# A change to a kernel

A Trainium2 kernel in raw Bass. Each change is traced through the code before it is run; then its result is given, and at the end why.

## The inputs

From the reference program:

~~~python
D_MODEL = 1024
BATCH = 1
SEQ = 256
DEPTH = 1
GLA_HEADS = 4
GLA_DK = D_MODEL // 16
GLA_DV = D_MODEL // 8
GLA_LOWRANK = 16
GLA_TAU = 16.0
GLA_CHUNK = 64
MOBA_HEADS = 4
MOBA_DH = 128
MOBA_BLOCK = 256
MOBA_TOPK = 3
MOBA_QCHUNK = 32
NUM_BUCKETS = 32
MAX_DISTANCE = 128
MAX_EXACT = NUM_BUCKETS // 2
D_FF = 2816
FFN_RES = 0.5
EPS = 1e-6
N_MOD = 9
GLA_QK_W = GLA_HEADS * GLA_DK
GLA_V_W = GLA_HEADS * GLA_DV
MOBA_W = MOBA_HEADS * MOBA_DH
IN_SIZES = (GLA_QK_W, GLA_QK_W, GLA_V_W, GLA_LOWRANK, GLA_V_W, MOBA_W, MOBA_W, MOBA_W, D_MODEL, D_MODEL)
IN_WIDTH = sum(IN_SIZES)
GDN_HEADS = 4
GDN_HEAD_DIM = 128
MLSTM_HEADS = 4
MLSTM_HEAD_DIM = 128
GDN_W = GDN_HEADS * GDN_HEAD_DIM
MLSTM_W = MLSTM_HEADS * MLSTM_HEAD_DIM
CONV_WIDTH = 4
GDN_CHUNK = 64
MLSTM_CHUNK = 64
PROJ_SIZES = (3 * GDN_W, GDN_W, GDN_HEADS, GDN_HEADS,
              2 * MLSTM_W, MLSTM_W, MLSTM_W, MLSTM_HEADS, MLSTM_HEADS)
PROJ_DIM = sum(PROJ_SIZES)
MEM_TOKENS = 256
XA_HEADS = 4
def setup_inputs(seed=0):
    out = dict(first_inputs(seed))
    for name, value in second_inputs(seed + 1).items():
        if name != "x":
            out[name + "_2"] = value
    return out
def setup_inputs(seed=0):
    import zlib
    import numpy as np
    out = dict(_drawn_inputs(seed))
    spreads = {}
    factors = {'b_ada': 4.973,
     'norm_ff1': 5.728,
     'norm_mix': 3.671,
     'b_gla_lr': 7.547,
     'gla_norm': 7.993,
     'rel_bias': 2.795,
     'norm_ff2': 5.901,
     'norm_mix_w_2': 6.364,
     'gdn_norm_w_2': 64.886,
     'mlstm_i_bias_2': 64.0,
     'mlstm_norm_w_2': 200.0,
     'norm_xa_w_2': 37.061,
     'norm_mem_w_2': 31.955,
     'norm_ffn_w_2': 200.0,
     'norm_final_w_2': 183.164}
    for name, (base, spread) in spreads.items():
        noise = np.random.default_rng([zlib.crc32(name.encode()), seed]).standard_normal(out[name].shape)
        drawn = base * np.exp(spread * noise) if base else spread * noise
        out[name] = __import__('jax').numpy.asarray(drawn.astype(out[name].dtype))
    for name, factor in factors.items():
        out[name] = (out[name] * factor).astype(out[name].dtype)
    return out
~~~

## The kernel

This version passes the check below. Parts that the changes do not touch are left out, as marked.

~~~python
import math
from contextlib import ExitStack
import numpy as np
import concourse.bass as bass
from concourse import mybir
F32 = mybir.dt.float32
F32R = mybir.dt.float32r
U32 = mybir.dt.uint32
ALU = mybir.AluOpType
ACT = mybir.ActivationFunctionType
AX = mybir.AxisListType.X
EPS = 1e-6
NEG = -1e30
SLOT = 1024
# ... lines 15 to 21 stand in the diff
class Queue:
    def __init__(self, eng, sem):
        self.eng, self.sem, self.n, self.seen = eng, sem, 0, {}
    def __call__(self, *tokens):
        need = {}
        stack = list(tokens)
        while stack:
# ... lines 29 to 34 left out
            sem, key, val = t
            if need.get(key, (None, 0))[1] < val:
                need[key] = (sem, val)
        for key, (sem, val) in need.items():
            if self.seen.get(key, 0) < val:
                self.eng.wait_ge(sem, val)
                self.seen[key] = val
        return self.eng
    def mark(self, ins):
        ins.then_inc(self.sem, 1)
        self.n += 1
        return (self.sem, id(self.sem), self.n)
    @property
    def last(self):
        return (self.sem, id(self.sem), self.n) if self.n else None
class DmaSem:
    def __init__(self, sem):
        self.sem, self.n = sem, 0
    def mark(self, ins):
        ins.then_inc(self.sem, 16)
        self.n += 16
        return (self.sem, id(self.sem), self.n)
# ... lines 57 to 60 left out
    def alloc(self, name, n):
        n = (n + 7) // 8 * 8
        assert name not in self.used, name
        self.free_list.sort(key=lambda x: x[0])
        for i in range(len(self.free_list)):
            a0, end, toks, j = self.free_list[i][0], self.free_list[i][0], [], i
            while j < len(self.free_list) and self.free_list[j][0] == end and end - a0 < n:
                end = self.free_list[j][1]
                toks = toks + self.free_list[j][2]
                j += 1
            if end - a0 >= n:
                last = self.free_list[j - 1]
                del self.free_list[i:j]
                if end > a0 + n:
                    self.free_list.append((a0 + n, end, last[2]))
                self.used[name] = (a0, a0 + n)
                return self.t[:, a0:a0 + n], toks
        raise MemoryError(f"{name} {n}: {sorted(self.free_list, key=lambda x: x[0])} {self.used}")
    def free(self, name, *toks):
        a, b = self.used.pop(name)
        self.free_list.append((a, b, [t for t in toks if t is not None]))
# ... lines 82 to 84 left out
    def take(self, n=1):
        for i in range(len(self.avail)):
            b = self.avail[i]
            run = [b + k for k in range(n)]
            if all(x in self.avail for x in run):
                for x in run:
                    self.avail.remove(x)
                return b, [self.tok.get(x) for x in run]
        raise MemoryError("banks")
    def ap(self, b, n=1):
        return self.ps[:, b * 512:(b + n) * 512]
    def give(self, b, n, *toks):
        for x in range(b, b + n):
            self.tok[x] = list(toks)
            self.avail.append(x)
def bc(ap, shape):
    return ap.broadcast_to(shape)
def build(nc, D, out, tap=None):
# ... lines 103 to 105 left out
def program(nc, D, out, ctx, tap):
    def sb(name, shape, dt=F32):
        return ctx.enter_context(nc.sbuf_tensor(name, shape, dt))
    def sem(name):
        return ctx.enter_context(nc.semaphore(name))
# ... lines 111 to 113 left out
    uhi = sb("uhi", [128, 2048], F32R)
    ulo = sb("ulo", [128, 2048], F32R)
    mhi = sb("mhi", [128, 2048], F32R)
    mlo = sb("mlo", [128, 2048], F32R)
    Ft = sb("Ft", [128, FSIZE])
    ps = ctx.enter_context(nc.psum_tensor("ps", [128, 4096], F32))
    V = Queue(nc.vector, sem("s_v"))
    A = Queue(nc.scalar, sem("s_a"))
    T = Queue(nc.tensor, sem("s_t"))
    P = Queue(nc.gpsimd, sem("s_p"))
    S = Queue(nc.sync, sem("s_s"))
    F = Arena(Ft, FSIZE)
    PB = Banks(ps)
    def load(name, dst, src, q=A, *toks):
        s = DmaSem(sem("d_" + name))
        return s.mark(q(*toks).dma_start(dst, src))
    cst, _ = F.alloc("cst", C_SIZE)
    t_cst = load("cst", cst[:, 0:C_SIZE], D["consts"])
    ident = cst[:, C_ID:C_ID + 128]
# ... lines 133 to 135 left out
    vec, _ = F.alloc("vec", 56)
    vecs = vec.rearrange("p (v k) -> p v k", v=7)
    t_vec = load("vec", vec, D["vecs"])
    cc, _ = F.alloc("cc", 8)
    t_cc = load("cc", cc, D["c"])
    bcol, _ = F.alloc("bcol", 72)
    t_bcol = load("bcol", bcol, D["b_ada_col"])
    bcol9 = bcol.rearrange("p (c k) -> p c k", c=9)
    ones, _ = F.alloc("ones", 128)
    t_ones = V.mark(V().memset(ones, 1.0))
    onescol = ones[:, 0:1]
    mhalf, _ = F.alloc("mhalf", 16)
    t_mhalf = P.mark(P().memset(mhalf, -0.5))
    stream = []
# ... lines 150 to 180 left out
    raw_sem = [DmaSem(sem(f"raw{i}")) for i in range(NRAW)]
    raw_free = [None] * NRAW
    loaded, prepped, freed_raw = {}, {}, set()
    spl_free = [None] * NSPL
    state = dict(load=0, prep=0, use=0, spl=0)
# ... lines 186 to 189 left out
    cact, _ = F.alloc("cact", 8)
    t_cact = A.mark(A(t_cc).activation(cact, cc, ACT.Silu))
    def pump_loads():
        while state["load"] < len(stream) and (
# ... lines 194 to 196 left out
            loaded[j] = raw_sem[s].mark(
# ... lines 198 to 203 left out
    def prep(j):
        kind = stream[j][0]
        src = raw[:, (j % NRAW) * SLOT:(j % NRAW + 1) * SLOT]
        if kind == "w":
            p = state["spl"] % NSPL
            state["spl"] += 1
            hi, lo = whi[:, p * SLOT:(p + 1) * SLOT], wlo[:, p * SLOT:(p + 1) * SLOT]
            t1 = A.mark(A(loaded[j], spl_free[p]).activation(hi, src, ACT.Copy))
            t2 = V.mark(V(loaded[j], spl_free[p], t1).tensor_tensor(lo, src, hi.bitcast(F32),
                                                                    ALU.subtract))
            spl_of[j] = (p, hi, lo, [t1, t2])
            free_raw(j, t2)
        elif kind == "ada":
            c, k = stream[j][2:]
            acc = accs[c % 2]
            if k == 0:
                assert c < 2 or c - 2 in ada_done
                t = V.mark(V(loaded[j], t_cact, acc_free[c % 2]).tensor_scalar(
                    acc, src, cact[:, 0:1], None, ALU.mult))
            else:
                t = V.mark(V(loaded[j], ada_tok[c][0]).scalar_tensor_tensor(
                    acc, src, cact[:, k:k + 1], acc, ALU.mult, ALU.add))
            ada_tok[c] = (t, k)
# ... lines 227 to 239 stand in the diff
            k = state["prep"]
            if k not in loaded:
                break
            prep(k)
            state["prep"] += 1
        assert j in spl_of, j
        return (j,) + spl_of[j]
# ... lines 247 to 250 left out
    def release(slot, tok):
        j, p = slot[0], slot[1]
        if p is None:
            free_raw(j, tok)
        else:
            spl_free[p] = tok
    pump_loads()
    modc, _ = F.alloc("modc", 72)
    modc9 = modc.rearrange("p (c k) -> p c k", c=9)
    gain, _ = F.alloc("gain", 24)
# ... lines 261 to 263 left out
        acc, ready = accs[c % 2], ada_tok[c][0]
# ... lines 265 to 305 left out
        st, junk, w, wj, toks = squares[name]
        toks[i] = A.mark(A(tok, w, wj, *toks.values()).activation(junk, src, ACT.Square, accum_out=st[:, i:i + 1]))
        return toks[i]
    def rms(src, name, src_tok):
# ... lines 310 to 313 left out
        st, junk, _, _, toks = squares.pop(name)
        F.free("junk_" + name, *toks.values())
        t = V.mark(V(*toks.values()).tensor_tensor(st[:, 4:6], st[:, 0:4:2], st[:, 1:4:2], ALU.add))
        t = V.mark(V(t).tensor_scalar(st[:, 4:6], st[:, 4:6], 1.0 / 1024, EPS, ALU.mult, ALU.add))
        t = P.mark(P(t, t_mhalf).tensor_tensor(st[:, 6:8], st[:, 4:6], mhalf[:, 0:2], ALU.pow))
        return st[:, 6:8], t
    def split_into(hi, lo, src, *toks):
# ... lines 321 to 332 stand in the diff
        for q in range(4):
            b, w = PB.take()
# ... lines 335 to 344 left out
            for k in (kk, kk + 1):
                d, oo = u[:, (k - kk) * 256:(k - kk + 1) * 256], o[:, (k - kk) * 256:(k - kk + 1) * 256]
                g1, s1 = gcol[:, k:k + 1], None if scol is None else scol[:, k:k + 1]
                if q % 2:
                    tv = V.mark(V(t, ctok, reads[1]).tensor_scalar(
                        d, oo, g1, s1, ALU.mult, ALU.bypass if s1 is None else ALU.add))
                elif s1 is None:
                    tv = A.mark(A(t, ctok, reads[0]).activation(d, oo, ACT.Copy, scale=g1))
                else:
                    tv = A.mark(A(t, ctok, reads[0]).activation(d, oo, ACT.Identity, scale=g1, bias=s1))
            ta = tv
            PB.give(b, 1, ta, tv)
            ts = split_into(hi[:, q * 512:(q + 1) * 512], lo[:, q * 512:(q + 1) * 512], u, ta, tv, war)
            reads[q % 2] = ts
            ready += [ts, ts]
        F.free("uf_" + name, *reads[0], *reads[1])
        F.free("dgr_" + name, T.last)
        F.free("rs_" + name, V.last)
        if want_row is not None:
            want_row(rs, t)
        return ready
    def col_tile(o, w_hi, w_lo, x_hi, x_lo, ready, wtok, nk=8, war=None):
        for k in range(nk):
            a, b = w_hi[:, k * 128:(k + 1) * 128], w_lo[:, k * 128:(k + 1) * 128]
            x, y = x_hi[:, k * 256:(k + 1) * 256], x_lo[:, k * 256:(k + 1) * 256]
            T(wtok, ready[k], war).matmul(o, a, x, start=(k == 0), stop=False)
            T().matmul(o, a, y, start=False, stop=False)
            m = T().matmul(o, b, x, start=False, stop=(k == nk - 1))
        return T.mark(m)
    def row_part(o, w_hi, w_lo, x_hi, x_lo, r, ks, ready, wtok, nk, war=None):
        for i, k in enumerate(ks):
            a, b = w_hi[:, i * 512:(i + 1) * 512], w_lo[:, i * 512:(i + 1) * 512]
            x = x_hi[:, k * 256 + r * 128:k * 256 + r * 128 + 128]
            y = x_lo[:, k * 256 + r * 128:k * 256 + r * 128 + 128]
            T(wtok, ready[k], war).matmul(o, x, a, start=(k == 0), stop=False)
# ... lines 380 to 387 stand in the diff
            release(s, t)
            PB.give(b, 1, evac(i, PB.ap(b)[:, 0:256], t))
            if after:
                after()
    def proj_row(x_hi, x_lo, ready, evac, n, after=None):
# ... lines 393 to 407 left out
        def f(o, t):
            return A.mark(A(t, war).activation(dst, o, ACT.Copy, scale=scale))
        return f
    h_, _ = F.alloc("h", 2048)
    h = h_.rearrange("p (r n) -> p r n", r=2)
    t_h = load("x", h, D["x"].rearrange("(r p) n -> p r n", p=128))
    h_tok = [t_h]
    def residual(g, gtok, norm):
        toks = []
        def f(i, r, o, t):
            hv = h[:, r, i * 512:(i + 1) * 512]
            if g is None:
                t = V.mark(V(t, h_tok[0]).tensor_tensor(hv, o, hv, ALU.add))
# ... lines 421 to 430 stand in the diff
        return f, toks
    def row_bc(name, n, src):
        ap, w = F.alloc(name, n)
        return ap, load(name, ap[:, 0:n], bc(src, [128, n]), P, w)
# ... lines 435 to 441 left out
            t = col_tile(PB.ap(b)[:, 0:256], sl[2], sl[3], mhi, mlo, mem_kv["ready"], sl[4], war=w)
# ... lines 443 to 467 left out
    def ffn(which, name, after):
        nonlocal m_free
        g = which
        c0 = 3 * which
        while which == 0 and len(ada_done) < 2:
            advance()
            ada_poll()
# ... lines 475 to 480 stand in the diff
            accb.append(b)
            accw.append(w)
        sg = [F.alloc(f"sg{i}", 256) for i in range(2)]
# ... lines 484 to 490 stand in the diff
            for r in range(2):
                for n in range(2):
                    o = PB.ap(accb[2 * n + r])
                    x = mhi[:, p * 256 + r * 128:p * 256 + r * 128 + 128]
                    y = mlo[:, p * 256 + r * 128:p * 256 + r * 128 + 128]
                    a, bb = s[2][:, n * 512:(n + 1) * 512], s[3][:, n * 512:(n + 1) * 512]
# ... lines 497 to 517 stand in the diff
            pfree[f % 2] = hid[f]
# ... lines 519 to 524 left out
        for i in range(2):
# ... lines 526 to 534 stand in the diff
    def tapf(name, ap, toks):
# ... lines 536 to 542 stand in the diff
            for r in range(2):
                hv = h[:, r, n * 512:(n + 1) * 512]
                toks.append(V.mark(V(t, tg).scalar_tensor_tensor(
                    hv, hv, rs[:, r:r + 1], g[:, n * 512:(n + 1) * 512], ALU.mult, ALU.mult)))
# ... lines 547 to 550 left out
        h_tok[0] = toks
# ... lines 552 to 554 left out
        st, w2 = F.alloc("hn_st" + name, 4 * n_heads)
# ... lines 556 to 566 left out
    def step(gens):
        while gens:
            g = gens.pop(0)
            try:
                next(g)
            except StopIteration:
# ... lines 573 to 622 stand in the diff
                                            pattern=[[0, 4], [-1, 128]], channel_multiplier=1))
        return b4, t3
# ... lines 625 to 628 left out
        b, wb = PB.take()
# ... lines 630 to 638 left out
        ta = A.mark(A(t, w1_).activation(e1, o, ACT.Abs))
        ta = A.mark(A(ta).activation(e1, e1, ACT.Exp, scale=-1.0))
        ta = A.mark(A(ta).activation(e1, e1, ACT.Ln, bias=1.0))
        tv = V.mark(V(t, ta, w).scalar_tensor_tensor(la, o, 0.0, e1, ALU.min, ALU.subtract))
# ... lines 643 to 647 left out
        b, wb = PB.take()
# ... lines 649 to 655 left out
        tb = A.mark(A(t, w).activation(bT, o, ACT.Copy, scale=1.0 / 16.0))
# ... lines 657 to 678 left out
        _, t_last = products(gq, gk, [st["gq_tok"], st["gk_tok"]], mask8(ident))
        yield
        half, lv = 128, -1
# ... lines 682 to 727 left out
        toks = []
# ... lines 729 to 774 left out
    def moba(st):
        mq, mk, mv, b4, bt = st["mq"], st["mk"], st["mv"], st["bias"], st["bias_tok"]
        L_, w = F.alloc("L", 1536)
        L = L_.rearrange("p (h n) -> p h n", h=4)
        tl = []
        for hh in range(4):
# ... lines 781 to 804 left out
        t1 = V.mark(V(t).tensor_tensor(L[:, :, 0:128], L[:, :, 0:128],
                                       bc(sm[:, 16:20].unsqueeze(2), [128, 4, 128]), ALU.mult))
        t2 = V.mark(V(t).tensor_tensor(L[:, :, 128:384], L[:, :, 128:384],
                                       bc(sm[:, 20:24].unsqueeze(2), [128, 4, 256]), ALU.mult))
# ... lines 809 to 812 left out
        for hh in range(4):
# ... lines 814 to 843 left out
    wlr, _ = F.alloc("wlr", 256)
    wlr_tok = load("wlr", wlr[0:16, :], D["w_gla_lr"])
    bgl, _ = F.alloc("bgl", 256)
# ... lines 847 to 850 left out
    def block1_mix():
        st = {}
# ... lines 853 to 872 stand in the diff
        def ev(i, o, t):
            d, w = (gq, wq) if i < 2 else (gk, wk)
# ... lines 875 to 881 stand in the diff
            return st["gv_tok"]
        proj_row(uhi, ulo, ready, evv, 1)
# ... lines 884 to 887 left out
        for nm in ("mq", "mk"):
# ... lines 889 to 897 left out
        proj_row(uhi, ulo, ready, evmv, 1, after=tick)
        gens.append(moba(st))
        gog, gog3, w = view("gog", 2, 512)
        gn, tg = row_bc("gn", 128, D["gla_norm"])
# ... lines 902 to 905 left out
        proj_row(uhi, ulo, ready, evg, 1, after=tick)
        st["gog"], st["gog_raw"], st["gn"], st["gn_tok"] = gog, gg, gn, tg
        sg_, w = F.alloc("sg", 4096)
        sg = sg_.rearrange("p (c n i) -> p c n i", c=2, n=8)
# ... lines 910 to 913 left out
        proj_col(uhi, ulo, ready, evs, 16, after=tick)
# ... lines 915 to 918 left out
        half = [A.mark(A(tsg).activation(sg[:, :, 4 * i:4 * i + 4, :], sg[:, :, 4 * i:4 * i + 4, :],
                                         ACT.Sigmoid)) for i in range(2)]
        pr, wp = F.alloc("pr", 1024)
        mrg, wg = F.alloc("mrg", 512)
        free = [[wp, wg], [wp, wg]]
        mready, war = [], T.last
        for n in range(8):
# ... lines 926 to 942 left out
            tm = V.mark(V(tv).tensor_tensor(mrg[:, y:y + 256], pr[:, x:x + 256], pr[:, x + 256:x + 512],
# ... lines 944 to 950 left out
        for nm in ("pr", "mrg"):
# ... lines 952 to 955 left out
        f, toks = residual(G[1], g_tok[1], "ff2")
        proj_row(mhi, mlo, mready, f, 2)
        F.free("G1", V.last)
        h_tok[0] = toks
    def stage_cols(src, toks, name, hi, lo, war):
        ready = []
        uf, wu = F.alloc("uf_" + name, 1024)
        reads = [wu, wu]
        for q in range(4):
# ... lines 965 to 973 left out
            ta = A.mark(A(t, reads[q % 2]).activation(u, o, ACT.Copy))
            PB.give(b, 1, ta)
            ts = split_into(hi[:, q * 512:(q + 1) * 512], lo[:, q * 512:(q + 1) * 512], u, ta, war)
            reads[q % 2] = ts
            ready += [ts, ts]
# ... lines 979 to 991 stand in the diff
        ln = ln_.rearrange("p (r c) -> p r c", r=2)
        sc_, w3 = F.alloc("sc16", 64)
        t = V.mark(V(t, tb, w).tensor_tensor(X, o[:, 0:32].rearrange("p (r c) -> p r c", r=2),
                                             bc(b16[:, 0:16].unsqueeze(1), [128, 2, 16]), ALU.add))
        PB.give(b, 1, t)
        ta = A.mark(A(t, w2).activation(ln_, X_, ACT.Abs))
        ta = A.mark(A(ta).activation(ln_, ln_, ACT.Exp, scale=-1.0))
        te = A.mark(A(tb).activation(b16[:, 20:24], b16[:, 16:20], ACT.Exp))
        ta = A.mark(A(ta).activation(ln_, ln_, ACT.Ln, bias=1.0))
# ... lines 1001 to 1004 left out
        t1 = V.mark(V(ta, t, w3).scalar_tensor_tensor(la, x4(0), 0.0, l4(0), ALU.max, ALU.add))
        t1 = V.mark(V(t1, te).scalar_tensor_tensor(la, la, -1.0, bc(b16[:, 20:24].unsqueeze(2),
                                                                    [128, 4, 2]), ALU.mult, ALU.mult))
        t2 = V.mark(V(t).tensor_copy(li, x4(8)))
        t3 = V.mark(V(ta).scalar_tensor_tensor(lf, x4(12), 0.0, l4(12), ALU.min, ALU.subtract))
        t4 = A.mark(A(t, w3).activation(beta, x4(4), ACT.Sigmoid))
        F.free("X16", t4, t3)
        F.free("ln16", t3)
# ... lines 1013 to 1018 stand in the diff
        gl = o[:, 8:16].rearrange("p (h r) -> p h r", r=2)
        bb = o[:, 16:24].rearrange("p (r h) -> p r h", r=2)
        T(t1, t_cst, wb).matmul(o[:, 0:8], causal, sc_[:, 0:8], start=True, stop=True)
# ... lines 1022 to 1028 left out
        tg = V.mark(V(t).tensor_copy(gc, g))
# ... lines 1030 to 1032 left out
        ta = A.mark(A(tg).activation(be, gc, ACT.Exp))
# ... lines 1034 to 1036 left out
        st.update(gc=gc, be=be, kd=kd, sj=sj, bm=bm, gc_tok=tg, be_tok=tbe, kd_tok=tkd, sj_tok=tsj,
                  bm_tok=t6)
# ... lines 1039 to 1043 left out
        def f(i, o, t):
            p, c, q = pads[i % 2][0], cv[i % 2][0], tiles[i]
            t0 = A.mark(A(t, state_["pad"][i % 2]).activation(p[:, 3:259], o, ACT.Copy))
            tc = V.mark(V(t0, wt_tok, state_["cv"][i % 2]).tensor_scalar(
                c, p[:, 3:259], wt[:, q * 4 + 3:q * 4 + 4], None, ALU.mult))
            for k in (2, 1, 0):
                tc = V.mark(V(tc).scalar_tensor_tensor(c, p[:, k:k + 256], wt[:, q * 4 + k:q * 4 + k + 1],
                                                       c, ALU.mult, ALU.add))
            state_["pad"][i % 2] = tc
            ts = A.mark(A(tc, wd).activation(dst(i), c, ACT.Silu))
            state_["cv"][i % 2] = ts
            toks.append(ts)
            return t0
# ... lines 1057 to 1062 left out
        b, wb = PB.take(2)
# ... lines 1064 to 1074 left out
        x, toks = st["gx"], st["gx_tok"]
# ... lines 1076 to 1078 left out
        b, wb = PB.take()
# ... lines 1080 to 1086 left out
        tv = V.mark(V(t, w).tensor_scalar(rn[:, 0:16], o[:, 0:16], EPS, None, ALU.add))
        PB.give(b, 1, tv)
        tv = P.mark(P(tv, t_mhalf).tensor_tensor(rn[:, 32:48], rn[:, 0:16], mhalf, ALU.pow))
        tv = V.mark(V(tv).tensor_scalar(rn[:, 32:40], rn[:, 32:40], 128.0 ** -0.5, None, ALU.mult))
# ... lines 1091 to 1108 left out
        tv = V.mark(V(t, st["gc_tok"], w).tensor_tensor(m3(DT), m3(o), b8(sc[:, 32:40]), ALU.subtract))
# ... lines 1110 to 1113 left out
        tv = V.mark(V(tv).tensor_scalar(DT, DT, 0.0, None, ALU.min))
# ... lines 1115 to 1122 left out
        for dst, ww, rhs, rt, mask in ((at, w, kb, tk, levels[:, 7, :]), (qk, w2, q, tn[0], causal)):
# ... lines 1124 to 1141 left out
        t0 = P.mark(P(w1_, t_cst).tensor_copy(m3(tm), mask8f(ident)))
        t1 = P.mark(P(w2_, t_cst).tensor_copy(m3(tt), mask8f(ident)))
# ... lines 1144 to 1185 left out
        for nm in ("gat", "al0", "al1", "gy", "tm"):
# ... lines 1187 to 1190 left out
        b, wb = PB.take(2)
# ... lines 1192 to 1200 left out
        b, wb = PB.take(2)
# ... lines 1202 to 1212 left out
        b, wb = PB.take()
        for hh in range(4):
# ... lines 1215 to 1221 left out
        b, wb = PB.take()
        for hh in range(4):
# ... lines 1224 to 1230 left out
        b, wb = PB.take()
        for hh in range(4):
# ... lines 1233 to 1238 left out
        b, wb = PB.take()
        for hh in range(4):
# ... lines 1241 to 1247 left out
        b, wb = PB.take()
        for hh in range(4):
# ... lines 1250 to 1257 left out
        b, wb = PB.take()
        for hh in range(4):
# ... lines 1260 to 1266 left out
        for nm in ("gqk", "qd", "tt", "kbe", "kdr", "vb", "vn", "wT", "s1"):
# ... lines 1268 to 1270 left out
    def mlstm(st):
        x, toks, mv, mvt = st["mx"], st["mx_tok"], st["mlv"], st["mlv_tok"]
# ... lines 1273 to 1280 left out
        for hh in range(4):
# ... lines 1282 to 1287 left out
        E = E_.rearrange("p (h n) -> p h n", h=4)
        te = []
        for hh in range(4):
# ... lines 1291 to 1301 left out
        for hh in range(4):
# ... lines 1303 to 1341 left out
        t1 = V.mark(V(t, st["bm_tok"], w).tensor_tensor(r4(dn[:, 0:8]), r4(od[:, 8:16]), st["bm"],
                                                        ALU.add))
        ta = A.mark(A(t1).activation(dn[:, 8:16], dn[:, 0:8], ACT.Exp, scale=-1.0))
        t2 = A.mark(A(t, t1).activation(dn[:, 16:24], od[:, 0:8], ACT.Abs))
        PB.give(bd, 1, t2)
        t2 = V.mark(V(t2, ta).tensor_tensor(dn[:, 16:24], dn[:, 16:24], dn[:, 8:16], ALU.max))
        t2 = V.mark(V(t2).reciprocal(dn[:, 24:32], dn[:, 16:24]))
        mo, w = F.alloc("mh", 1024)
        res = []
        for r in range(2):
            b, tb = bn[r]
            tr = V.mark(V(t2, tb, w).tensor_tensor(
                mo[:, r * 512:(r + 1) * 512].rearrange("p (h d) -> p h d", h=4),
                PB.ap(b).rearrange("p (h d) -> p h d", h=4), b8(dn[:, 24 + 4 * r:28 + 4 * r], 4), ALU.mult))
            PB.give(b, 1, tr)
# ... lines 1357 to 1375 stand in the diff
        def tick():
            step(gens)
# ... lines 1378 to 1385 left out
        proj_row(uhi, ulo, ready, evz, 1, after=tick)
# ... lines 1387 to 1391 left out
        proj_col(uhi, ulo, ready, f, 8, after=tick)
        done()
        F.free("convw", V.last)
        _, mlv, w3 = view("mlv", 2, 512)
# ... lines 1396 to 1400 left out
        proj_row(uhi, ulo, ready, evv, 1, after=tick)
# ... lines 1402 to 1407 left out
        proj_row(uhi, ulo, ready, evo, 1, after=tick)
        F.free("mln", *mg)
        gens.append(mlstm(st))
        for _ in memory_kv():
# ... lines 1412 to 1420 left out
        toks = []
# ... lines 1422 to 1426 left out
        for nm in ("go", "mh", "gz", "mo", "sc16", "bm16"):
            F.free(nm, *toks)
        mready = stage_cols(mix, toks, "mixed", mhi, mlo, T.last)
        F.free("mixed", T.last)
# ... lines 1431 to 1436 stand in the diff
        q_, q, w = view("xq", 8, 256)
        tq = []
        def ev(i, o, t):
            tq.append(copy_evac(q[:, i, :], 1.0, w)(o, t))
            return tq[-1]
# ... lines 1442 to 1448 left out
        war = T.last
        hs = {}
        def scores(hh):
            b, wb = PB.take()
            o = PB.ap(b)
            for r in range(2):
                for d in range(2):
                    m = T(tq[2 * hh + d], mem_kv["tok"], wb).matmul(
                        o[:, r * 256:(r + 1) * 256], q[:, 2 * hh + d, r * 128:(r + 1) * 128],
                        kT[:, 2 * hh + d, :], start=(d == 0), stop=(d == 1))
            t = T.mark(m)
            o3 = o.rearrange("p (r n) -> p r n", r=2)
            c = 2 * hh
            t1 = V.mark(V(t, wsm).tensor_reduce(sm[:, c:c + 2], o3, AX, ALU.max))
            t1 = V.mark(V(t1).tensor_scalar(sm[:, c:c + 2], sm[:, c:c + 2], -1.0 / 16.0, None, ALU.mult))
            for r in range(2):
                ta = A.mark(A(t1, wp).activation(p[:, hh, r, :], o3[:, r, :], ACT.Exp,
                                                 bias=sm[:, c + r:c + r + 1], scale=1.0 / 16.0,
                                                 accum_out=sm[:, 8 + c + r:9 + c + r]))
            PB.give(b, 1, ta)
            t2 = V.mark(V(ta).reciprocal(sm[:, 16 + c:18 + c], sm[:, 8 + c:10 + c]))
            hs[hh] = V.mark(V(t2).tensor_tensor(p[:, hh], p[:, hh],
                                                bc(sm[:, 16 + c:18 + c].unsqueeze(2), [128, 2, 256]),
                                                ALU.mult))
        def values(hh):
            b, wb = PB.take()
            o = PB.ap(b)
            for mm in range(2):
                for r in range(2):
                    m = T(hs[hh], wb).transpose(o[:, mm * 256 + r * 128:mm * 256 + r * 128 + 128],
                                                p[:, hh, r, mm * 128:(mm + 1) * 128], ident)
            t = T.mark(m)
            t = A.mark(A(t, wpt).activation(pt[:, hh].rearrange("p m i -> p (m i)"), o, ACT.Copy))
            PB.give(b, 1, t)
            b, wb = PB.take()
            o = PB.ap(b)
            for d in range(2):
                for mm in range(2):
                    m = T(t, wb).matmul(o[:, d * 256:(d + 1) * 256],
                                        vR[:, mm, hh * 256 + d * 128:hh * 256 + d * 128 + 128],
                                        pt[:, hh, mm, :], start=(mm == 0), stop=(mm == 1))
            t = T.mark(m)
            t = A.mark(A(t, wo_, hs.get("o")).activation(otmp, PB.ap(b), ACT.Copy))
            PB.give(b, 1, t)
# ... lines 1493 to 1524 stand in the diff
        xn_, wx = F.alloc("xn", 2048)
        xn = xn_.rearrange("p (r n) -> p r n", r=2)
        t_row = [V.mark(V(wx, tgw, hold["t"]).scalar_tensor_tensor(
            xn[:, r, :], h[:, r, :], hold["rs"][:, r:r + 1], gw, ALU.mult, ALU.mult)) for r in range(2)]
        F.free("ffn_row", *t_row)
        accb = []
        for _ in range(4):
            accb.append(PB.take())
        gb = [F.alloc(f"gb{i}", 1024) for i in range(NG)]
        gsem = [DmaSem(sem(f"gb{i}")) for i in range(NG)]
# ... lines 1535 to 1541 left out
        scs, sw = F.alloc("pscore", 512)
# ... lines 1543 to 1546 left out
        wk, ww = F.alloc("pwork", 1024)
# ... lines 1548 to 1566 left out
        def route(hh):
# ... lines 1568 to 1615 left out
            for half in range(2):
# ... lines 1617 to 1620 left out
                t1 = V.mark(V(t, fr["wk"], t_io).tensor_tensor(
                    w2, bc(pf.unsqueeze(2), [128, 32, 16]), bc(io.unsqueeze(1), [128, 32, 16]),
                    ALU.is_equal))
                t1 = V.mark(V(t1).tensor_tensor(w4, w4, bc(nf.unsqueeze(2), [128, 2, 16, 16]), ALU.mult))
# ... lines 1625 to 1642 left out
            t1 = V.mark(V(t1).tensor_tensor(g3, g3, bc(sm[:, 4:6].unsqueeze(2), [128, 2, 16]), ALU.mult))
            fr["sm"] = t1
            gate_tok[hh] = t1
        def gather(table, r, hh, s):
# ... lines 1647 to 1649 left out
            t = gsem[i].mark(P(id_tok[hh], gfree[i]).indirect_dma_start(
# ... lines 1651 to 1670 left out
        slots = [(r, s) for s in range(16) for r in range(2)]
        for _ in route(0):
            pass
        for hh in range(9):
# ... lines 1675 to 1687 left out
            if hh < 8:
                c = slice(hh * 32, (hh + 1) * 32)
                ta = A.mark(A(td, wgw).activation(wgt[:, c], dots[:, c], ACT.Gelu))
                dot_tok[hh] = V.mark(V(ta, gate_tok[hh]).tensor_tensor(wgt[:, c], wgt[:, c],
                                                                       gates[:, c], ALU.mult))
        toks = []
        for r in range(2):
            for n in range(2):
                hv = h[:, r, n * 512:(n + 1) * 512]
                b, _ = accb[r * 2 + n]
                t = V.mark(V(T.last, h_tok[0]).tensor_tensor(hv, hv, PB.ap(b), ALU.add))
                PB.give(b, 1, t)
                toks.append(t)
# ... lines 1701 to 1706 stand in the diff
    tapf("h2", h, h_tok[0])
    ffn(2, "ff2", "norm_final")
# ... lines 1709 to 1718 left out
    so = DmaSem(sem("s_out"))
# ... lines 1720 to 1740 left out
        half = 64 >> l
# ... lines 1742 to 1747 left out
    oh = np.zeros((32, 512), np.float32)
# ... lines 1749 to 1754 left out
        oh[b, col] = 1.0
# ... lines 1756 to 1817 left out
~~~

## The check

Each version is built for the chip and then run in the instruction-level simulator with its race detector on. The run must end, and the outputs must be finite and agree with the reference within bounds. A version can fail by a data race, a semaphore race, a deadlock, NaN or inf, wrong values, a read of memory that it has not written, or a refusal by the build. The simulator fills memory that was never written with NaN and refuses most reads of bytes that still belong to an earlier tile.

## Change 1, to the kernel above

~~~diff
--- before.py
+++ after.py
@@ -15,7 +15,7 @@
 NRAW = 6
 NSPL = 4
 LOOK = 2
-FSIZE = 29952
+FSIZE = 29632
 (C_ID, C_UP, C_LV, C_CA) = (0, 128, 640, 640 + 1024)
 C_SIZE = 640 + 1024 + 128
 V_FF1, V_MIX, V_FF2, V_MIX2, V_XA, V_MEM, V_FFN = range(7)
@@ -227,13 +227,23 @@
             free_raw(j, t)
         else:
             spl_of[j] = (None, src, None, [loaded[j]])
-    def next_slot():
+    def prefetch(count):
+        n, j = 0, state["use"]
+        while j < len(stream) and n < count:
+            n += stream[j][0] != "ada"
+            if state["prep"] <= j:
+                if j not in loaded:
+                    return
+                prep(j)
+                state["prep"] += 1
+            j += 1
+    def next_slot(look=LOOK):
         while stream[state["use"]][0] == "ada":
             state["use"] += 1
         j = state["use"]
         state["use"] += 1
         n, upto_j = 0, j
-        while upto_j < len(stream) - 1 and n < LOOK:
+        while upto_j < len(stream) - 1 and n < look:
             upto_j += 1
             n += stream[upto_j][0] != "ada"
         while state["prep"] <= upto_j:
@@ -321,12 +331,13 @@
         t1 = A.mark(A(*toks).activation(hi, src, ACT.Copy))
         t2 = V.mark(V(t1, *toks).tensor_tensor(lo, src, hi.bitcast(F32), ALU.subtract))
         return [t1, t2]
-    def norm_cols(src, src_tok, gcol, scol, ctok, name, hi, lo, war, want_row=None):
+    def norm_cols(src, src_tok, gcol, scol, ctok, name, hi, lo, war, want_row=None, ahead=3):
         rs, t = rms(src, name, src_tok)
         dgr_, wd = F.alloc("dgr_" + name, 256)
         dgr = dgr_.rearrange("p (r n) -> p r n", r=2)
         td = [V.mark(V(t, wd, t_cst).tensor_scalar(dgr[:, r, :], ident, rs[:, r:r + 1], None, ALU.mult))
               for r in range(2)]
+        prefetch(ahead)
         uf, wu = F.alloc("uf_" + name, 1024)
         ready = []
         reads = [wu, wu]
@@ -380,8 +391,28 @@
             T().matmul(o, x, b, start=False, stop=False)
             m = T().matmul(o, y, a, start=False, stop=(k == nk - 1))
         return T.mark(m)
-    def proj_col(x_hi, x_lo, ready, evac, n, war=None, after=None):
-        for i in range(n):
+    def col_group(n, x_hi, x_lo, ready):
+        slots = [next_slot(NSPL - 1 - i) for i in range(n)]
+        banks = [PB.take() for _ in range(n)]
+        toks = []
+        for q in range(4):
+            for s, (b, w) in zip(slots, banks):
+                o = PB.ap(b)[:, 0:256]
+                for k in (2 * q, 2 * q + 1):
+                    a, c = s[2][:, k * 128:(k + 1) * 128], s[3][:, k * 128:(k + 1) * 128]
+                    x, y = x_hi[:, k * 256:(k + 1) * 256], x_lo[:, k * 256:(k + 1) * 256]
+                    T(s[4], ready[k], w).matmul(o, a, x, start=(k == 0), stop=False)
+                    T().matmul(o, a, y, start=False, stop=False)
+                    m = T().matmul(o, c, x, start=False, stop=(k == 7))
+                if q == 3:
+                    toks.append(T.mark(m))
+                    release(s, toks[-1])
+        return [(b, PB.ap(b)[:, 0:256], t) for (b, _), t in zip(banks, toks)]
+    def proj_col(x_hi, x_lo, ready, evac, n, war=None, after=None, group=0):
+        if group:
+            for i, (b, o, t) in enumerate(col_group(group, x_hi, x_lo, ready)):
+                PB.give(b, 1, evac(i, o, t))
+        for i in range(group, n):
             s = next_slot()
             b, w = PB.take()
             t = col_tile(PB.ap(b)[:, 0:256], s[2], s[3], x_hi, x_lo, ready, s[4], war=w)
@@ -421,10 +452,12 @@
                 toks.append(t)
                 square(norm, 2 * r + i, hv, t)
                 return t
-            tmp, w = F.alloc("restmp", 512)
+            nm = f"restmp{r}{i}"
+            tmp, w = F.alloc(nm, 512)
             t1 = V.mark(V(t, gtok, w).tensor_tensor(tmp, o, g[:, i * 512:(i + 1) * 512], ALU.mult))
-            t2 = V.mark(V(t1, h_tok[0]).tensor_tensor(hv, hv, tmp, ALU.add))
-            F.free("restmp", t2)
+            E = V if i else P
+            t2 = E.mark(E(t1, h_tok[0]).tensor_tensor(hv, hv, tmp, ALU.add))
+            F.free(nm, t2)
             toks.append(t2)
             square(norm, 2 * r + i, hv, t2)
             return t1
@@ -475,6 +508,7 @@
         ada_poll()
         ready = norm_cols(h, h_tok, gain3[:, g, :], modc9[:, c0, :], [mod_tok[c0], mod_tok[c0 + 1]],
                           name, uhi, ulo, T.last)
+        first = col_group(3, uhi, ulo, ready)
         accb, accw = [], []
         for _ in range(4):
             b, w = PB.take()
@@ -484,7 +518,7 @@
         pr = [F.alloc(f"pr{i}", 256) for i in range(2)]
         sfree, pfree = [sg[0][1], sg[1][1]], [pr[0][1], pr[1][1]]
         hfree = [m_free] * 4
-        hid = {}
+        hid, down_tok = {}, [None, None]
         def down(f):
             s = next_slot()
             p = f % 4
@@ -497,21 +531,33 @@
                     T(s[4], hid[f], accw[2 * n + r]).matmul(o, x, a, start=(f == 0), stop=False)
                     T().matmul(o, x, bb, start=False, stop=False)
                     m = T().matmul(o, y, a, start=False, stop=(f == 21))
-            t = T.mark(m)
-            release(s, t)
-            hfree[p] = t
+                down_tok[r] = T.mark(m)
+            release(s, down_tok[1])
+            hfree[p] = down_tok[1]
         for f in range(22):
-            b, w = PB.take()
-            o = PB.ap(b)
-            for half in range(2):
-                s = next_slot()
-                t = col_tile(o[:, half * 256:(half + 1) * 256], s[2], s[3], uhi, ulo, ready, s[4], war=w)
-                release(s, t)
-            ta = A.mark(A(t, sfree[f % 2]).activation(sg[f % 2][0], o[:, 0:256], ACT.Silu))
-            tv = V.mark(V(t, ta, pfree[f % 2]).tensor_tensor(pr[f % 2][0], o[:, 256:512], sg[f % 2][0],
-                                                             ALU.mult))
+            if first:
+                parts = [first.pop(0) for _ in range(min(2, len(first)))]
+            else:
+                parts = []
+            if len(parts) < 2:
+                b, w = PB.take()
+                for half in range(len(parts), 2):
+                    s = next_slot()
+                    o = PB.ap(b)[:, half * 256:(half + 1) * 256]
+                    t = col_tile(o, s[2], s[3], uhi, ulo, ready, s[4], war=w)
+                    release(s, t)
+                    parts.append((b, o, t))
+            (bg, og, tg), (bu, ou, tu) = parts
+            ta = A.mark(A(tg, tu, sfree[f % 2]).activation(sg[f % 2][0], og, ACT.Silu))
+            tv = V.mark(V(tu, ta, pfree[f % 2]).tensor_tensor(pr[f % 2][0], ou, sg[f % 2][0], ALU.mult))
             sfree[f % 2] = tv
-            PB.give(b, 1, ta, tv)
+            PB.give(bg, 1, ta, tv)
+            if bu != bg:
+                PB.give(bu, 1, tv)
+            if f == 1 and which == 0:
+                bias.extend(make_bias())
+            if f == 1 and which == 2:
+                early_loads()
             p = f % 4
             hid[f] = split_into(mhi[:, p * 256:(p + 1) * 256], mlo[:, p * 256:(p + 1) * 256],
                                 pr[f % 2][0], tv, hfree[p])
@@ -526,9 +572,9 @@
             F.free(f"sg{i}", sfree[i])
             F.free(f"pr{i}", *pfree[i])
         f, toks = residual(G[g], g_tok[g], after)
-        for n in range(2):
-            for r in range(2):
-                tr = f(n, r, PB.ap(accb[2 * n + r]), T.last)
+        for r in range(2):
+            for n in range(2):
+                tr = f(n, r, PB.ap(accb[2 * n + r]), down_tok[r])
                 PB.give(accb[2 * n + r], 1, tr)
         F.free(f"G{g}", V.last)
         h_tok[0] = toks
@@ -536,7 +582,7 @@
         if tap:
             tap(name, ap, S, toks)
     def final_rows(name, after=None):
-        g, tg = row_bc("g_" + name, 1024, D[name])
+        g, tg = early[name]
         rs, t = rms(h, name, h_tok[0])
         toks = []
         for n in range(2):
@@ -573,50 +619,45 @@
                 continue
             gens.append(g)
             return
-    def small_rows(name, ready):
-        w, ww = F.alloc("sw_" + name, 128)
-        t = load("sw_" + name, w, D[name], S, ww)
-        ts = split_into(sw_hi[:, :], sw_lo[:, :], w, t, T.last)
-        F.free("sw_" + name, *ts)
+    sw_hi = sb("sw_hi", [128, 256], F32R)
+    sw_lo = sb("sw_lo", [128, 256], F32R)
+    sw, _ = F.alloc("sw", 256)
+    t_sw = [load(f"sw{i}", sw[:, i * 128:(i + 1) * 128], D[n]) for i, n in enumerate(("w_in_glr", "w_in2_16"))]
+    sw_tok = split_into(sw_hi[:, :], sw_lo[:, :], sw, t_sw)
+    F.free("sw", *sw_tok)
+    def small_cols(i, ready):
         b, wb = PB.take()
-        o = PB.ap(b)
-        for r in range(2):
-            for k in range(8):
-                x = uhi[:, k * 256 + r * 128:k * 256 + r * 128 + 128]
-                y = ulo[:, k * 256 + r * 128:k * 256 + r * 128 + 128]
-                a, bb = sw_hi[:, k * 16:k * 16 + 16], sw_lo[:, k * 16:k * 16 + 16]
-                T(ready[k], ts, wb).matmul(o[:, r * 16:r * 16 + 16], x, a, start=(k == 0), stop=False)
-                T().matmul(o[:, r * 16:r * 16 + 16], x, bb, start=False, stop=False)
-                m = T().matmul(o[:, r * 16:r * 16 + 16], y, a, start=False, stop=(k == 7))
+        o = PB.ap(b)[0:16, 0:256]
+        for k in range(8):
+            x, y = uhi[:, k * 256:(k + 1) * 256], ulo[:, k * 256:(k + 1) * 256]
+            c = slice(i * 128 + k * 16, i * 128 + k * 16 + 16)
+            T(ready[k], sw_tok, wb).matmul(o, sw_hi[:, c], x, start=(k == 0), stop=False)
+            T().matmul(o, sw_hi[:, c], y, start=False, stop=False)
+            m = T().matmul(o, sw_lo[:, c], x, start=False, stop=(k == 7))
         return b, o, T.mark(m)
-    sw_hi = sb("sw_hi", [128, 128], F32R)
-    sw_lo = sb("sw_lo", [128, 128], F32R)
     def make_bias():
         oh, w = F.alloc("oh", 512)
-        toh = load("oh", oh[0:32, :], D["buckets"], A, w)
+        toh = load("oh", oh[0:32, :], D["buckets"], P, w)
         rb, w = F.alloc("rb", 8)
-        trb = load("rb", rb[0:32, 0:4], D["rel_bias_t"], A, w)
-        fb, wf = F.alloc("fb", 2048)
-        toks = []
-        for hh in range(4):
-            b, w = PB.take()
-            t = T.mark(T(toh, trb, w).matmul(PB.ap(b), bc(rb[0:32, hh:hh + 1], [32, 128]), oh[0:32, :],
-                                             start=True, stop=True))
-            t = A.mark(A(t, wf).activation(fb[:, hh * 512:(hh + 1) * 512], PB.ap(b), ACT.Copy))
-            PB.give(b, 1, t)
-            toks.append(t)
+        trb = load("rb", rb[0:32, 0:4], D["rel_bias_t"], P, w)
+        fb, wf = F.alloc("fb", 512)
+        b, w = PB.take()
+        t = T.mark(T(toh, trb, w).matmul(PB.ap(b)[0:4, :], rb[0:32, 0:4], oh[0:32, :], start=True, stop=True))
+        t = A.mark(A(t, wf).activation(fb[0:4, :], PB.ap(b)[0:4, :], ACT.Copy))
+        PB.give(b, 1, t)
         F.free("oh", T.last)
         F.free("rb", T.last)
         skew = D["skew"]
         s = DmaSem(sem("d_skew"))
-        t = s.mark(A(toks).dma_start(skew, fb))
+        t = s.mark(P(t).dma_start(skew.rearrange("p (h n) -> h p n", h=4),
+                                  bc(fb[0:4, :].unsqueeze(1), [4, 128, 512])))
         F.free("fb", t)
         bias, wb = F.alloc("bias", 1536)
         b4 = bias.rearrange("p (h n) -> p h n", h=4)
         s2 = DmaSem(sem("d_skew2"))
         for r, base, off, n in ((0, 255, 0, 128), (1, 127, 128, 256)):
             src = bass.AP(skew.tensor, skew.offset + base, [(2047, 128), (512, 4), (1, n)])
-            t2 = s2.mark(A(t, wb).dma_start(b4[:, :, off:off + n], src))
+            t2 = s2.mark(P(t, wb).dma_start(b4[:, :, off:off + n], src))
         for off in (0, 256):
             t3 = P.mark(P(t2).affine_select(out=b4[:, :, off:off + 128], in_=b4[:, :, off:off + 128],
                                             compare_op=ALU.is_ge, fill=NEG, base=0,
@@ -853,20 +894,7 @@
         ada_poll()
         ready = norm_cols(h, h_tok[0], gain3[:, 1, :], modc9[:, 3, :], [mod_tok[3], mod_tok[4]],
                           "mix", uhi, ulo, T.last)
-        st["bias"], st["bias_tok"] = make_bias()
-        b, o, t = small_rows("w_in_glr", ready)
-        gr, w = F.alloc("gr", 32)
-        t = A.mark(A(t, w).activation(gr, o[:, 0:32], ACT.Copy))
-        PB.give(b, 1, t)
-        b, wb = PB.take()
-        o = PB.ap(b)
-        for r in range(2):
-            m = T(t, t_cst, wb).transpose(o[0:16, r * 128:(r + 1) * 128], gr[:, r * 16:r * 16 + 16], ident)
-        t = T.mark(m)
-        F.free("gr", t)
-        st["glrT"], w = F.alloc("glrT", 256)
-        st["glr_tok"] = A.mark(A(t, w).activation(st["glrT"][0:16, :], o[0:16, 0:256], ACT.Copy))
-        PB.give(b, 1, st["glr_tok"])
+        st["bias"], st["bias_tok"] = bias
         gq, _, wq = view("gq", 2, 256)
         gk, _, wk = view("gk", 2, 256)
         st["gq"], st["gk"] = gq, gk
@@ -875,7 +903,11 @@
             t = copy_evac(d[:, (i % 2) * 256:(i % 2) * 256 + 256], 0.125 if i < 2 else 1.0, w)(o, t)
             st["gq_tok" if i < 2 else "gk_tok"] = t
             return t
-        proj_col(uhi, ulo, ready, ev, 4)
+        proj_col(uhi, ulo, ready, ev, 4, group=3)
+        b, o, t = small_cols(0, ready)
+        st["glrT"], w = F.alloc("glrT", 256)
+        st["glr_tok"] = A.mark(A(t, w).activation(st["glrT"][0:16, :], o, ACT.Copy))
+        PB.give(b, 1, st["glr_tok"])
         _, st["gv"], wv = view("gv", 2, 512)
         def evv(i, r, o, t):
             st["gv_tok"] = copy_evac(st["gv"][:, r, :], 1.0, wv)(o, t)
@@ -979,13 +1011,19 @@
         F.free("uf_" + name, reads[0], reads[1])
         return ready
     def scalars16(st, ready):
-        b16, w = F.alloc("b16", 24)
-        t0 = P.mark(P(w).memset(b16, 0.0))
-        s = DmaSem(sem("d_b16"))
-        for c, nm in ((0, "gdn_dt_bias_2"), (8, "mlstm_i_bias_2"), (12, "mlstm_f_bias_2"),
-                      (16, "gdn_a_log_2")):
-            tb = s.mark(P(t0).dma_start(b16[:, c:c + 4], bc(D[nm], [128, 4])))
-        b, o, t = small_rows("w_in2_16", ready)
+        b16, tb = early["b16"]
+        b, o, t = small_cols(1, ready)
+        xt, w = F.alloc("x16t", 256)
+        t = A.mark(A(t, w).activation(xt[0:16, :], o, ACT.Copy))
+        PB.give(b, 1, t)
+        yield
+        b, wb = PB.take()
+        o = PB.ap(b)
+        for r in range(2):
+            m = T(t, t_cst, wb).transpose(o[:, r * 16:r * 16 + 16], xt[0:16, r * 128:(r + 1) * 128],
+                                          ident[0:16, 0:16])
+        t = T.mark(m)
+        F.free("x16t", t)
         X_, w = F.alloc("X16", 32)
         X = X_.rearrange("p (r c) -> p r c", r=2)
         ln_, w2 = F.alloc("ln16", 32)
@@ -1013,6 +1051,7 @@
         F.free("b16", t1)
         st.update(la=la, beta=beta, li=li, lf=lf, la_tok=t1, beta_tok=t4, li_tok=t2, lf_tok=t3,
                   sc=sc_, v=v)
+        yield
         b, wb = PB.take()
         o = PB.ap(b)
         g = o[:, 0:8].rearrange("p (h r) -> p h r", r=2)
@@ -1357,19 +1396,34 @@
             res.append(tr)
         F.free("dn", *res)
         st["mh"], st["mh_tok"] = mo, res
+    early = {}
+    def early_loads():
+        early["norm_final"] = row_bc("g_norm_final", 1024, D["norm_final"])
+        wt, w = F.alloc("convw", 80)
+        early["conv"] = wt, load("convw", wt, D["conv_w"], P, w)
+        early["gn"] = row_bc("gdnn", 128, D["gdn_norm_w_2"])
+        early["mn"] = row_bc("mln", 512, D["mlstm_norm_w_2"])
+        b16, w = F.alloc("b16", 24)
+        t0 = P.mark(P(w).memset(b16, 0.0))
+        s = DmaSem(sem("d_b16"))
+        for c, nm in ((0, "gdn_dt_bias_2"), (8, "mlstm_i_bias_2"), (12, "mlstm_f_bias_2"),
+                      (16, "gdn_a_log_2")):
+            tb = s.mark(P(t0).dma_start(b16[:, c:c + 4], bc(D[nm], [128, 4])))
+        early["b16"] = b16, tb
     def block2_mix():
         st = {}
-        wt, w = F.alloc("convw", 80)
-        wt_tok = load("convw", wt, D["conv_w"], P, w)
-        gn, tgn = row_bc("gdnn", 128, D["gdn_norm_w_2"])
-        mn, tmn = row_bc("mln", 512, D["mlstm_norm_w_2"])
+        wt, wt_tok = early["conv"]
+        gn, tgn = early["gn"]
+        mn, tmn = early["mn"]
         ready = norm_cols(h, h_tok[0], vecs[:, V_MIX2, :], None, t_vec, "mix2", uhi, ulo, T.last)
-        scalars16(st, ready)
         gx, w = F.alloc("gx", 3072)
         st["gx"], st["gx_tok"] = gx, []
         f, done = conv_evac(list(range(12)), lambda i: gx[:, i * 256:(i + 1) * 256], wt, wt_tok, w,
                             st["gx_tok"])
-        proj_col(uhi, ulo, ready, f, 12)
+        sc16 = [scalars16(st, ready)]
+        proj_col(uhi, ulo, ready, f, 12, after=lambda: step(sc16), group=3)
+        while sc16:
+            step(sc16)
         done()
         memory_norm()
         gens = [gdn(st)]
@@ -1431,6 +1485,13 @@
         f, tk = residual(None, None, "xa")
         proj_row(mhi, mlo, mready, f, 2)
         h_tok[0] = tk
+    def peer_loads():
+        early["ffn_row"] = row_bc("ffn_row", 1024, D["norm_ffn_w_row"])
+        sk, w = F.alloc("subk", 2048)
+        early["subk"] = sk, load("subk", sk, D["sub_keys"], P, w)
+        io, w = F.alloc("iota16", 16)
+        early["iota16"] = io, load("iota16", io, D["iota16"], P, w)
+        early["norm_final_w_2"] = row_bc("g_norm_final_w_2", 1024, D["norm_final_w_2"])
     def cross_attention():
         ready = norm_cols(h, h_tok[0], vecs[:, V_XA, :], None, t_vec, "xa", uhi, ulo, T.last)
         kT, vR = mem_kv["k"], mem_kv["v"]
@@ -1493,32 +1554,34 @@
             ts = split_into(mhi[:, hh * 512:(hh + 1) * 512], mlo[:, hh * 512:(hh + 1) * 512], otmp, t, war)
             hs["o"] = ts
             oready[2 * hh] = oready[2 * hh + 1] = ts
-        for n in range(4):
+        for i, (b, o, t) in enumerate(col_group(3, uhi, ulo, ready)):
+            PB.give(b, 1, ev(i, o, t))
+        for n in range(6):
             for i in (2 * n, 2 * n + 1):
-                s = next_slot()
-                b, wb = PB.take()
-                t = col_tile(PB.ap(b)[:, 0:256], s[2], s[3], uhi, ulo, ready, s[4], war=wb)
-                release(s, t)
-                PB.give(b, 1, ev(i, PB.ap(b)[:, 0:256], t))
-            scores(n)
-            if n:
-                values(n - 1)
-        values(3)
+                if 3 <= i < 8:
+                    s = next_slot()
+                    b, wb = PB.take()
+                    t = col_tile(PB.ap(b)[:, 0:256], s[2], s[3], uhi, ulo, ready, s[4], war=wb)
+                    release(s, t)
+                    PB.give(b, 1, ev(i, PB.ap(b)[:, 0:256], t))
+            if 1 <= n < 5:
+                scores(n - 1)
+            if n >= 2:
+                values(n - 2)
         for nm in ("xq", "xp", "xpt", "xsm"):
             F.free(nm, T.last, V.last)
         F.free("xo", hs["o"])
         F.free("kT", T.last)
         F.free("vR", T.last)
+        peer_loads()
         f, tk = residual(None, None, "ffn")
         proj_row(mhi, mlo, oready, f, 2)
         h_tok[0] = tk
     def peer():
         NG = 12
-        gw, tgw = row_bc("ffn_row", 1024, D["norm_ffn_w_row"])
-        sk, w = F.alloc("subk", 2048)
-        t_sk = load("subk", sk, D["sub_keys"], P, w)
-        io, w = F.alloc("iota16", 16)
-        t_io = load("iota16", io, D["iota16"], P, w)
+        gw, tgw = early["ffn_row"]
+        sk, t_sk = early["subk"]
+        io, t_io = early["iota16"]
         hold = {}
         ready = norm_cols(h, h_tok[0], vecs[:, V_FFN, :], None, t_vec, "ffn", uhi, ulo, T.last,
                           want_row=lambda rs, t: hold.update(rs=rs, t=t))
@@ -1701,6 +1764,7 @@
         for i in range(NG):
             F.free(f"gb{i}", gfree[i])
         h_tok[0] = toks
+    bias = []
     ffn(0, "ff1", "mix")
     tapf("h1", h, h_tok[0])
     block1_mix()
~~~

### Trace

1. The hunks, in order.
- FSIZE drops by 320 words.
- `prefetch` is new and `next_slot` gains `look`. They touch the raw ring and the `whi`/`wlo` slots.
- `norm_cols` calls `prefetch(3)`.
- `col_group` runs n weight tiles into n banks, and `proj_col` gains `group`.
- `residual` renames its temporaries and moves the i=0 add to gpsimd.
- `ffn` gets `first`, `down_tok`, split bank pairs, and calls to `make_bias` and `early_loads`. The final loop order is swapped.
- `final_rows` takes `early[name]`.
- `small_rows` becomes `small_cols` with a preloaded `sw_hi`/`sw_lo` of 256 columns.
- `make_bias` uses 4 partitions and the P queue.
- `block1_mix` loses the transposes of `gr`.
- `scalars16` becomes a generator with a transpose of `x16t`.
- `early_loads`/`peer_loads` hoist DMAs.
- The cross-attention loop is skewed.

2. Split slots. Does looking ahead overwrite a slot still in use? NSPL is 4. `col_group(3)` calls `next_slot(3)`, `(2)`, `(1)`. With first tile j these prepare up to j+3, j+1+2 and j+2+1, all the same end, so four slots j..j+3 are live. Slot j+4 would reuse j's slot, and it is prepared only after `release(s, toks[-1])` has set `spl_free`. The next default call takes j+3 and looks to j+5; those reuse the slots of j and j+1, both released. `prefetch(3)` prepares at most use..use+2, and `norm_cols` runs with no slot outstanding. If a tile is not loaded it returns. No stale `spl_free` token is used.

3. The prepared `ada` pieces assert `c - 2 in ada_done`. The stream's construction is left out. One more tile of look-ahead moves `ada` work only slightly earlier, and nothing printed shows the assert reached.

4. Banks in `ffn`. `col_group` takes 3 and `accb` takes 4, so 7 of 8 are held.
- f=0 pops two parts and takes nothing. It gives both back: `PB.give(bg, 1, ta, tv)` and, since `bu != bg`, `PB.give(bu, 1, tv)`.
- f=1 pops one part and takes a bank; `range(1, 2)` writes columns 256:512 of it. `ta` waits `tg, tu`, and `tv` waits `tu, ta`. After the gives four banks are free, and `make_bias` takes one.
- f=2..21 uses one bank with both halves. ScalarE starts after `tu`, VectorE after `ta`, so no two engines meet in it, and it is given once.

5. Group accumulation. In `col_group` q runs 0..3, with k = 0,1 up to 6,7. Each tile has its own bank and `start` only at k=0. The interleaving crosses banks, not groups in one bank, so the Trainium skill's PSUM rule on `first_mm` clearing another group's bits does not bite. `stop` comes at k=7 in the third product and the mark follows it.

6. `down_tok`. For r=0 the mark follows n=0 and n=1, covering `accb[0]` and `accb[2]`; r=1 covers `accb[1]` and `accb[3]`. The final loop reads `accb[2*n+r]` under `down_tok[r]`. TensorE may still write the r=1 banks while VectorE reads r=0's: different banks. TensorE matmuls complete in program order, so the r mark covers its pair. `hfree[p]` takes the later token.

7. `residual` on gpsimd. Its operands `hv` and `tmp` are SBUF, so the engine is legal, and PSUM `o` stays with VectorE. `E(t1, h_tok[0])` orders it after the product and the previous h. Do older readers of h race with the P write? The transposes of h precede the projection matmul that `t` marks, VectorE waits `t`, and P waits `t1`. Earlier squares were awaited in `rms`. The new square waits `t2`. `F.free(nm, t2)` hands P's token to the next user of the bytes. `F.free("G…", V.last)` covers every product read, as G is read by VectorE only.

8. `make_bias`. lhsT is `rb[0:32, 0:4]` and rhs `oh[0:32, :]`, giving [4, 512] in one bank. Every row h is the old broadcast row. The DMA writes `skew` as h, p, n from a source with a zero middle step, which the Trainium skill's DMA page permits for sources. All 128×2048 elements get the old values. The read waits the full count of `d_skew`; its highest address is 2047·127+1536+127+255 = 261887, below 262144. `affine_select` waits 32 on `d_skew2`, so both loads have landed. `bias` is filled before `block1_mix` unpacks its two items.

9. `small_cols`. Output is [16, 256], stationary `sw_hi[:, c]` is [128, 16], moving is [128, 256]. i=0 takes columns 0:128 and i=1 128:256, both loaded and split under `sw_tok`. This is directly the old `glrT`. The products are hi·x, hi·y and lo·x, as before.

10. `scalars16`. `x16t[0:16, r*128:…]` with `ident[0:16, 0:16]` gives [128, 16] at columns r*16, the layout X reads. No bank is held over either yield. After group 3, `after` runs 9 times; three steps finish it, and `while sc16` guards the rest before `gdn(st)` reads `gc`. `uhi` is untouched meanwhile. `b16` has its memset awaited before four DMAs, and `tb` is 64, so column 16:24 is complete.

11. Cross attention. The group makes tiles 0..2. n=1 makes tile 3 and runs scores(0), which needs 0,1. n=2 makes 4,5, then scores(1) with 2,3 and values(0). n=3 makes 6,7, then scores(2), values(1). n=4: scores(3), values(2). n=5: values(3). All of `tq` exists at each use.

12. Hoisted loads. Names agree: `g_norm_final`, `convw`, `gdnn`, `mln`, `b16`, `ffn_row`, `subk`, `iota16`. `early_loads` runs in `ffn(2, …)` before its consumers, and `row_bc` passes the allocation's tokens to P. Every awaited token comes from an instruction already emitted, so no cycle forms.

13. Space. The new `sw_hi`/`sw_lo` add 256 words and F gives back 320, so SBUF shrinks by 256 bytes per partition. Visible sum in words: 29632 + 8192 + 6144 + 8192 + 512 = 52672, or 210688 bytes against about 212992. Inside the arena, longer-lived tiles could fragment it. Its total cannot be formed from printed lines; the peer phase adds 1024 words for `g_norm_final_w_2`.

14. Weighing. No fault was met. The riskiest new access is the gpsimd update of h, closed by `E(t1, h_tok[0])` and the square's wait on `t2`. The next is slot reuse, closed by `next_slot(NSPL - 1 - i)`. What remains is an arena that may not fit or an `ada` assert, neither of them shown. The forecast is a pass.

Verdict before the run: it passes the check (chance of passing: 83 in 100).

### Result

The version failed with a data race.

~~~text
RaceCondition: Single-core race (core 0)
WRITE(Ft) without proper synchronization with prior op READ(Ft) which is Activation instruction #9, but this WRITE is only synchronized with Activation instructions through #0. The current op is SDMA packets on HWDGE queue of Activation (qActDynamicHW) engines 0,1,2,3,4,5,6,7,8,9,10,11,12,13,14,15 (#7 on engine 0).
Prior Instruction I-68 : ACT Activation wait:S[d_sw0]>=16 out=[dt.float32r@sw_hi_set:[[256, 128], [1, 256]]] in=[dt.float32@Ft_set+6272:[[29632, 128], [1, 256]], 0, 1, 0] func=ActivationFunctionType.Copy  update:S[s_a]++1
Current Instruction I-73 : ACT DMACopy out=[dt.float32@Ft_set+6272:[[29632, 16], [1, 256]]] in=[dt.float32@w_gla_lr_set:[[256, 16], [1, 256]]] queue=qActDynamicHW mode=Copy oob_is_err=True cce_op=AluOpType.bypass single_packet=False ant_dge_precooked=True  update:S[d_wlr]+=16
~~~

## Trying a fix

The prior operation, I-68, is the Activation copy in `split_into(sw_hi[:, :], sw_lo[:, :], sw, t_sw)`, Activation instruction #9, which reads 256 words of `Ft` from word 6272. The current one, I-73, is the load of `w_gla_lr` into 16 partitions at the same words, ordered only through Activation instruction #0. The change adds `F.free("sw", *sw_tok)` at setup. `wlr, _ = F.alloc("wlr", 256)` then gets exactly those 256 words, but discards both split tokens, and `load("wlr", ...)` waits on none. Issuing the DMA from the Activation queue does not make it wait for that engine's read. The load must wait for the copy and also for VectorE's subtraction, which reads `sw` too. Passing the allocation's tokens supplies both and keeps the preload and the reuse. No other printed setup allocation that drops tokens follows an early free into these bytes: `wlr` consumes them before `bgl`.

~~~diff
--- before.py
+++ after.py
@@ -883,6 +883,6 @@
         F.free("mv", T.last)
         st["obT"], st["obT_tok"] = obT, to
-    wlr, _ = F.alloc("wlr", 256)
-    wlr_tok = load("wlr", wlr[0:16, :], D["w_gla_lr"])
+    wlr, w_wlr = F.alloc("wlr", 256)
+    wlr_tok = load("wlr", wlr[0:16, :], D["w_gla_lr"], A, w_wlr)
     bgl, _ = F.alloc("bgl", 256)
     bgl_tok = load("bgl", bgl[0:1, :], D["b_gla_lr"])
~~~

The DMA will wait for both readers of `sw`, whose instructions were emitted earlier and depend only on earlier loads, so no cycle appears. Allocation order and space totals stay the same, and the build already completed. `bgl` still takes words past the reused block. The remaining risk is a later race or wrong value that this early stop hid, above all in the gpsimd updates, the hoisted loads or left-out lines. A pass is more likely than not. Chance of passing: 75 in 100.

The patched version failed with a data race.

~~~text
RaceCondition: Single-core race (core 0)
WRITE(Ft) without proper synchronization with prior op READ(Ft) which is DVE instruction #835, but this WRITE is only synchronized with DVE instructions through #834.
Prior Instruction I-10584 : DVE TensorScalarPtr wait:S[s_v]>=834 out=[dt.float32@Ft_set+9856:[[29632, 128], [1, 1024]]] in=[dt.float32@Ft_set+4224:[[29632, 128], [1, 1024]], dt.float32@Ft_set+3118:[[29632, 128], [1, 1]], dt.float32@Ft_set+2072:[[29632, 128], [1, 1024]]] op0=AluOpType.mult reverse0=False op1=AluOpType.mult reverse1=False apply_transpose=False is_tensor_scalar_addr=False is_scalar_tensor_tensor=True is_tensor_tensor_scan=False negate_second_output=False  update:S[s_v]++1
[cut]
~~~

### A second try, on top of the first

The run shows that the first fault is gone and that it hid another; the message is cut before the writing operation. Prior operation I-10584, DVE #835, reads `h` at word 4224, `ffn_row` at 2072 and a scalar at 3118: it is the r=0 product in `t_row`. The write waits only through #834. In `norm_cols`, `F.free("rs_" + name, V.last)` runs before `want_row(rs, t)`, so the freed bytes carry the last split's token, and `peer` reads `rs` afterwards. I-10584's own wait at 834 fits `xn` reusing `uf_ffn`, freed just before. `ffn_row` is freed with both `t_row` tokens, and `h` stays allocated. Hoisting `ffn_row`, `subk` and `iota16` changed the arena, so a later tile likely now lands on `rs`. A repair must free `rs_ffn` only after both products, with their tokens; `peer` is the only printed caller passing `want_row`.

~~~diff
--- before.py
+++ after.py
@@ -371,6 +371,7 @@
         F.free("uf_" + name, *reads[0], *reads[1])
         F.free("dgr_" + name, T.last)
-        F.free("rs_" + name, V.last)
-        if want_row is not None:
+        if want_row is None:
+            F.free("rs_" + name, V.last)
+        else:
             want_row(rs, t)
         return ready
@@ -1591,4 +1592,5 @@
             xn[:, r, :], h[:, r, :], hold["rs"][:, r:r + 1], gw, ALU.mult, ALU.mult)) for r in range(2)]
         F.free("ffn_row", *t_row)
+        F.free("rs_ffn", *t_row)
         accb = []
         for _ in range(4):
~~~

Any tile that takes the bytes of `rs` now inherits both `t_row` tokens, so its write follows #835 and #836. Only `xn` is allocated while `rs` is held longer; it sits at 9856, away from 3112, and the block is free again before the `gb` tiles, so the layout should stay the same. The kernel had already run to the peer phase. What remains is a later fault in the routing, the gathers or the final rows. Chance of passing: 85 in 100.

The patched version passed the check.

The run confirms both patches together on the simulator; a chip was not run. They cure the faults: the `wlr` load waits for both readers of `sw`, and `rs_ffn` is freed with the `t_row` tokens. That the write fell on `rs` is inferred, since the message is cut: I-10584 reads its scalar at word 3118, and the patch that changes only the free of `rs_ffn` ended the fault. Which tile was written there is not printed. The Activation queue now waits for VectorE's subtraction before it issues the `wlr` load. `bgl, _ = F.alloc("bgl", 256)` still drops its tokens and relies on placement.

## Why change 1 failed

The kernel code decides the case: `F.alloc` returns the freed tokens of the bytes it hands out, and the new owner's first write has to be ordered after them. Before the change `small_rows` allocated and freed its scratch inside the mix blocks, so no freed `sw` bytes lay open when `wlr` was placed.

The second fault has the mirror rule: a tile has to be freed with tokens that cover its last readers. `norm_cols` freed `rs` before `peer` read it, in the earlier kernel too. The printed lines do not show whether the placement of later tiles or some other wait covered it there; the hoisted allocations changed the placement.

A chip could be harmed by the first fault (not run): nothing waits for completion, so the DMA can overwrite the 256 words of `sw` in partitions 0 to 15 before VectorE subtracts, spoiling `sw_lo`.

The trace in hindsight. Step 9 is where the first fault was passed by. It covered who fills `sw_hi`/`sw_lo` ("both loaded and split under `sw_tok`") but never followed `F.free("sw", *sw_tok)` to the next owner of the bytes. Step 7 did follow a freed token for G, and step 12 noted that "`row_bc` passes the allocation's tokens to P" without looking at setup loads that do not use `row_bc`.

Step 12 is also where the second was passed by. It matched the names of the hoisted tiles but did not ask which later tile would now land on bytes freed too early, such as those of `F.free("rs_" + name, V.last)`.

Step 13 treated the arena as a question of size and fragmentation, not of which tokens go with reused bytes. Step 14 then left only arena fit and the `ada` assert as open risks, which was false: the reuse of freed bytes was a third. The sum in step 13, 52672 words or 210688 bytes, recounts correctly. The address 261887 in step 8 is also right.

To carry over. When a change moves an allocation or a free in a token-passing arena, list every later `alloc` whose token result is discarded and every `free` that stands before a last reader, and check whether a new owner can land on those bytes.
